# A change to a kernel

A Trainium2 kernel in raw Bass. Each change is traced through the code before it is run; then its result is given, and at the end why.

## The inputs

From the reference program:

~~~python
D_MODEL = 1024
BATCH = 1
SEQ = 256
DEPTH = 2
DEC_BATCH = 1
DEC_SEQ = 64
PAST_LEN = 128
CHUNK = 64
Q_BLOCK = 128
EPS = 1e-6
ROPE_THETA = 10000.0
H_A = 4
DK_A = 48
DV_A = 96
GATE_RANK = 16
GATE_TAU = 16.0
W_B = 256
CONV_W = 3
H_C = 4
D_C = 48
DV_C = 2 * D_C
MIX_WIDTH = H_A * DV_A + W_B + H_C * DV_C
IN_SIZES = (H_A * DK_A, H_A * DK_A, H_A * DV_A, GATE_RANK, H_A * DV_A,
            W_B, W_B, W_B, H_C * 2 * D_C, H_C * 2 * D_C, H_C * DV_C)
N_IN = sum(IN_SIZES)
D_FF = 2816
N_EXPERTS = 8
TOP_K = 2
D_FF_E = 3584
N_DENSE = (DEPTH + 1) // 2
N_MOE = DEPTH // 2
kernel_name = 'hymba_gla_conv_diffattn_streaming_step'
F32 = jnp.float32
_drawn_inputs = setup_inputs
def setup_inputs(seed: int = 0) -> dict:
    key = jax.random.key(seed)
    it = iter(list(jax.random.split(key, 32)))
    def nrm(shape, scale):
        return jax.random.normal(next(it), shape, F32) * scale
    def gain(shape):
        return 1.0 + 0.02 * jax.random.normal(next(it), shape, F32)
    return {
        'x_prompt': nrm((BATCH, SEQ, D_MODEL), 1.0),
        'x_sample': nrm((DEC_BATCH, DEC_SEQ, D_MODEL), 1.0),
        'state_gla': nrm((DEPTH, DEC_BATCH, H_A, DK_A, DV_A), 0.5),
        'state_conv': nrm((DEPTH, DEC_BATCH, CONV_W - 1, W_B), 1.0),
        'cache_k': nrm((DEPTH, DEC_BATCH, PAST_LEN, H_C, 2, D_C), 1.0),
        'cache_v': nrm((DEPTH, DEC_BATCH, PAST_LEN, H_C, DV_C), 1.0),
        'g_mix': gain((DEPTH, D_MODEL)),
        'w_in': nrm((DEPTH, D_MODEL, N_IN), D_MODEL ** -0.5),
        'w_g2': nrm((DEPTH, GATE_RANK, H_A * DK_A), GATE_RANK ** -0.5),
        'b_g2': nrm((DEPTH, H_A * DK_A), 0.1),
        'g_gla': gain((DEPTH, DV_A)),
        'w_conv': nrm((DEPTH, CONV_W, W_B), CONV_W ** -0.5),
        'g_q': gain((DEPTH, D_C)),
        'g_k': gain((DEPTH, D_C)),
        'lambda_q1': nrm((DEPTH, D_C), 0.1),
        'lambda_k1': nrm((DEPTH, D_C), 0.1),
        'lambda_q2': nrm((DEPTH, D_C), 0.1),
        'lambda_k2': nrm((DEPTH, D_C), 0.1),
        'g_sub': gain((DEPTH, DV_C)),
        'w_out': nrm((DEPTH, MIX_WIDTH, D_MODEL), MIX_WIDTH ** -0.5),
        'g_ffn': gain((DEPTH, D_MODEL)),
        'ffn_w_gate': nrm((N_DENSE, D_MODEL, D_FF), D_MODEL ** -0.5),
        'ffn_w_up': nrm((N_DENSE, D_MODEL, D_FF), D_MODEL ** -0.5),
        'ffn_w_down': nrm((N_DENSE, D_FF, D_MODEL), D_FF ** -0.5),
        'w_router': nrm((N_MOE, D_MODEL, N_EXPERTS), D_MODEL ** -0.5),
        'moe_w_gate': nrm((N_MOE, N_EXPERTS, D_MODEL, D_FF_E), D_MODEL ** -0.5),
        'moe_w_up': nrm((N_MOE, N_EXPERTS, D_MODEL, D_FF_E), D_MODEL ** -0.5),
        'moe_w_down': nrm((N_MOE, N_EXPERTS, D_FF_E, D_MODEL), D_FF_E ** -0.5),
    }
def setup_inputs(seed=0):
    import zlib
    import numpy as np
    out = dict(_drawn_inputs(seed))
    spreads = {}
    factors = {'g_gla': 8.863, 'g_sub': 4.133, 'g_ffn': 3.105}
    for name, (base, spread) in spreads.items():
        noise = np.random.default_rng([zlib.crc32(name.encode()), seed]).standard_normal(out[name].shape)
        drawn = base * np.exp(spread * noise) if base else spread * noise
        out[name] = jnp.asarray(drawn.astype(out[name].dtype))
    for name, factor in factors.items():
        out[name] = (out[name] * factor).astype(out[name].dtype)
    return out
~~~

## The kernel

This version passes the check below. Parts that the changes do not touch are left out, as marked.

~~~python
from contextlib import ExitStack
import numpy as np
import concourse.bass as bass
from concourse import mybir
F32 = mybir.dt.float32
FR = mybir.dt.float32r
BF = mybir.dt.bfloat16
I32 = mybir.dt.int32
U32 = mybir.dt.uint32
ALU = mybir.AluOpType
ACT = mybir.ActivationFunctionType
AX_X = mybir.AxisListType.X
P = 128
D = 1024
KB = D // P
SEQ, DEC, PAST = 256, 64, 128
T = SEQ + DEC
TILES = [(0, 128), (128, 128), (256, 64)]
NT = len(TILES)
CH = 64
CHUNKS = [(0, 0), (0, 64), (1, 0), (1, 64), (2, 0)]
H = 4
# ... lines 23 to 26 left out
DEPTH = 2
EPS = 1e-6
# ... lines 29 to 35 left out
LAM0 = [0.8 - 0.6 * float(np.exp(-0.3 * l)) for l in range(DEPTH)]
# ... lines 37 to 49 left out
RING = 3
# ... lines 51 to 58 left out
for _l in range(DEPTH):
# ... lines 60 to 116 left out
FILL = [("vc", 2), ("va", 0), ("va", 1), ("va", 2), ("bb", 0), ("bb", 1), ("cb", 0), ("cb", 1), ("hb", 0), ("hb", 1), ("ra", 0), ("ra", 1)]
Q_FILL = 12
JOBS = {r: [] for r in "CTSOD"}
# ... lines 120 to 130 stand in the diff
            JOBS["T"].append(("at", _l, _n - 2))
        if _n in (0, 1):
            JOBS["T"] += [("tok", "vc", _l, _n + 1), ("qt", _l, _n + 1)]
        if _n in (2, 3, 4):
            JOBS["T"] += [("tok", "va", _l, _n - 2), ("kd", _l, _n - 2)]
# ... lines 136 to 142 stand in the diff
    if _l == 0:
        JOBS["D"] += [("ss", 1), ("R", 1)]
        for _f in range(FB):
            JOBS["C"].append(("g", _f))
            JOBS["T"].append(("u", _f))
        for _o in range(KB):
            JOBS[DN_RING[_o]].append(("dT", _o))
JOBS["S"] += [("xk", t, 0) for t in range(NT)]
JOBS["C"] += [("xk", t, 1) for t in range(NT)]
JOBS["D"] += [("lg",), ("lgr",), ("own",)]
JOBS["T"] += [("rk",), ("cnt",)]
class PsumRing:
    def __init__(self, banks, jobs, full, free):
        self.banks, self.full, self.free = banks, full, free
        self.n = {j: i for i, j in enumerate(jobs)}
        assert len(self.n) == len(jobs)
        self.count = len(jobs)
    def bank(self, job):
        return self.banks[self.n[job] % len(self.banks)]
    def begin(self, pe, job):
        n = self.n[job]
        if n >= len(self.banks):
            pe.wait_ge(self.free, n - len(self.banks) + 1)
        return self.bank(job)
    def filled(self, job):
        return self.n[job] + 1
    emptied = filled
class Steps:
    def __init__(self, eng, sem):
        self.eng, self.sem, self.n = eng, sem, 0
    def __call__(self, ins):
        self.wait(self.mark(ins))
    def mark(self, ins):
        ins.then_inc(self.sem, 1)
        self.n += 1
        return self.n
    def wait(self, n):
        self.eng.wait_ge(self.sem, n)
def build(nc, A, O):
# ... lines 182 to 184 left out
    with ExitStack() as ctx:
        def sb(name, shape, dt=F32, stack=ctx):
            return stack.enter_context(nc.sbuf_tensor(name, shape, dt))
        def sem(name):
            return ctx.enter_context(nc.semaphore(name))
# ... lines 190 to 194 left out
        RC = PsumRing(banks[0:2], JOBS["C"], sem("C_full"), sem("C_free"))
        RT = PsumRing(banks[2:4], JOBS["T"], sem("T_full"), sem("T_free"))
        RS = PsumRing(banks[4:6], JOBS["S"], sem("S_full"), sem("S_free"))
        RO = PsumRing(banks[6:7], JOBS["O"], sem("O_full"), sem("O_free"))
        RD = PsumRing(banks[7:8], JOBS["D"], sem("D_full"), sem("D_free"))
        RING_OF = {"C": RC, "T": RT, "S": RS, "O": RO, "D": RD}
        layers = ExitStack()
        xT_lo = sb("xT_lo", [P, KB, T], FR, layers)
# ... lines 203 to 205 left out
        before = ExitStack()
# ... lines 207 to 218 left out
        pcol = sb("pcol", [P, 60])
# ... lines 220 to 225 left out
        var = sb("var", [P, DEPTH + 1, NT])
# ... lines 227 to 232 left out
        def C(name, rows=P):
# ... lines 234 to 238 left out
        def gcol(norm):
            at = (norm % 2) * 16 + (norm // 2) * 8
            return pcol[:, at:at + 8]
# ... lines 242 to 252 left out
        xhat = sb("xhat", [P, NT, D], F32, front)
        xR = sb("xR", [P, KB, T], F32, front)
        xT_hi = sb("xT_hi", [P, KB, T], FR, front)
# ... lines 256 to 262 left out
        att = sb("att", [P, NT, H, CH], F32, front)
# ... lines 264 to 276 left out
        y_rows = ExitStack()
        sb("below_y_lo", [P, 10 * T], F32, y_rows)
        y_lo = sb("y_lo", [P, KB, T], FR, y_rows)
        y_rows.close()
        gla = mb("gla", [P, 9, 2, T])
        qr, kr, cum, d1, z, e1, ed, eb, qb = [gla[:, i] for i in range(9)]
        eq, ek = z, e1
        glaf = gla[:].rearrange("p i r n -> p (i r n)")
        sraT = glaf[:, 0:3 * T].rearrange("p (k n) -> p k n", k=3)
# ... lines 286 to 291 stand in the diff
        kdn = mb("kdn", [P, NT, 2, P])
        sq = mb("sq", [P, 2, H * DV])
        t1 = mb("t1", [P, 8 * DK])
# ... lines 295 to 364 left out
        loop_only = ExitStack()
        hmT_lo = sb("hmT_lo", [P, FEB, P], FR, loop_only)
        loop_only.close()
        def raw_piece(i):
            s = PSLOT[i % PR]
            return raw[:, s * PIECE:(s + 1) * PIECE]
# ... lines 371 to 377 stand in the diff
        hi_ready, lo_ready, piece_used, th_ready = sem("hi_ready"), sem("lo_ready"), sem("piece_used"), sem("th_ready")
        cut_hi_ready, cut_lo_ready, cut_used, hT_ready = sem("cut_hi_ready"), sem("cut_lo_ready"), sem("cut_used"), sem("hT_ready")
        xhi_ready, xlo_ready = sem("xhi_ready"), sem("xlo_ready")
        sqx_ready, acc_ready, var_ready, rstd_ready, diag_ready = (
            sem("sqx_ready"), sem("acc_ready"), sem("var_ready"), sem("rstd_ready"), sem("diag_ready"))
        gain_ready, tables_ready, lam_exp = sem("gain_ready"), sem("tables_ready"), sem("lam_exp")
        rows_sq, ss_ready, rs_ready = sem("rows_sq"), sem("ss_ready"), sem("rs_ready")
        sq_ready = sem("sq_ready")
        ln_ready, d_ready, exps_ready, gk_ready, qb_ready = sem("ln_ready"), sem("d_ready"), sem("exps_ready"), sem("gk_ready"), sem("qb_ready")
        qk_normed, rope_ready = sem("qk_normed"), sem("rope_ready")
        yb_ready = sem("yb_ready")
        y_normed, yc2_ready = sem("y_normed"), sem("yc2_ready")
        sra_ready, ya_gated, silu_ready, yhi_ready, ylo_ready = sem("sra_ready"), sem("ya_gated"), sem("silu_ready"), sem("yhi_ready"), sem("ylo_ready")
        nm_ready, ratio_ready, am_ready = sem("nm_ready"), sem("ratio_ready"), sem("am_ready")
        k_out, v_out, st_out, cv_out = sem("k_out"), sem("v_out"), sem("st_out"), sem("cv_out")
        hx_out, gate_in, gate_out, M_ready = sem("hx_out"), sem("gate_in"), sem("gate_out"), sem("M_ready")
        G_ready, own_ready, tags_ready, idx_ready, pairs_ready = sem("G_ready"), sem("own_ready"), sem("tags_ready"), sem("idx_ready"), sem("pairs_ready")
        lgT_ready, x0_full, x0_left, x0_right, table_zero, table_out, table_in = sem("lgT_ready"), sem("x0_full"), sem("x0_left"), sem("x0_right"), sem("table_zero"), sem("table_out"), sem("table_in")
        idc_ready, isc_ready, xg_in, rows_out, masks_ready, now_ready = sem("idc_ready"), sem("isc_ready"), sem("xg_in"), sem("rows_out"), sem("masks_ready"), sem("now_ready")
        g_free, u_free = sem("g_free"), sem("u_free")
        t_full, t_free, y_free = sem("t_full"), sem("t_free"), sem("y_free")
        pe_step, dve_step, act_step, pool_step = sem("pe_step"), sem("dve_step"), sem("act_step"), sem("pool_step")
# ... lines 400 to 407 left out
        def wait_cut_used(eng, q):
            c = CUTS[q]
            if c[2] in ("wo", "d"):
                if is_last_row_cut(c):
                    R, job = (RING_OF[WO_RING[4 * c[4] + 3]], ("wo", c[3], 4 * c[4] + 3)) if c[2] == "wo" else \
                        (RING_OF[DN_RING[4 * c[3] + 3]], ("dT", 4 * c[3] + 3))
                    eng.wait_ge(R.full, R.filled(job))
                else:
                    eng.wait_ge(cut_used, ROW_CUTS.index(q) + 1)
            else:
                R = RT if c[2] == "u" else RC
                eng.wait_ge(R.full, R.filled(c[2:]))
# ... lines 420 to 433 left out
        def norm_end(i, o):
            R, job = [(RING_OF[XT_RING[o]], ("xt", o)), (RING_OF[WO_RING[o]], ("wo", 0, o)),
                      (RING_OF[DN_RING[o]], ("dT", o)), (RING_OF[WO_RING[o]], ("wo", 1, o))][i]
            return R, job
# ... lines 438 to 443 left out
        def _(sp):
            def cols(w, a, n):
                return w[:, a:a + n].rearrange("(k p) n -> p k n", p=P)
            def source(u):
# ... lines 448 to 450 left out
                if kind == "d":
                    n = min(4, FB - 4 * u[2])
                    return A["ffn_w_down"][0, 512 * u[2]:512 * u[2] + P * n, 512 * u[1]:512 * u[1] + 512].rearrange("(b p) n -> p b n", p=P), (n, 512)
                if kind == "wo":
                    return A["w_out"][u[1], 512 * u[3]:512 * u[3] + 512, 512 * u[2]:512 * u[2] + 512].rearrange("(b p) n -> p b n", p=P), (4, 512)
                return cols(A["w_in"][u[1]], u[2], u[3]), (KB, u[3])
            sp.wait_ge(prow_zero, 1)
            sp.dma_start(prow[0:16, :], A["g_mix"].rearrange("l (k p) -> (l k) p", p=P)).then_inc(prow_in, 16)
            sp.dma_start(prow[16:32, :], A["g_ffn"].rearrange("l (k p) -> (l k) p", p=P)).then_inc(prow_in, 16)
# ... lines 460 to 474 stand in the diff
                        sp.dma_start(wga[:, l], A["w_in"][l, :, GA:GA + GR].rearrange("(k p) n -> p k n", p=P)).then_inc(wga_in, 16)
                src, (b, w) = source(u)
                if n >= RING:
                    sp.wait_ge(cut_lo_ready, LAST_CUT[n - RING] + 1)
                sp.dma_start(ring[:, n % RING, 0:b * w].rearrange("p (b n) -> p b n", b=b), src).then_inc(ring_full[n % RING], 16)
            wg_v = A["moe_w_gate"][0].rearrange("e (k p) n -> e p k n", p=P)
            wu_v = A["moe_w_up"][0].rearrange("e (k p) n -> e p k n", p=P)
            wd_v = A["moe_w_down"][0].rearrange("e (c p b) n -> e c p b n", b=4, p=P)
            def pair(e, first, begin=False):
                for i in range(2 * NP):
                    h, q = divmod(i, NP)
                    j, half = q // 2, q % 2
                    if begin and i < PR:
                        if i == 0:
                            sp.wait_ge(rope_ready, 6 * DEPTH)
                            sp.wait_ge(RT.full, RT.filled(("tok", "va", 1, 2)))
                        elif i <= RING:
                            sp.wait_ge(cut_lo_ready, LAST_CUT[len(UNITS) - RING + i - 1] + 1)
                        elif i == RING + 1:
                            R, job = norm_end(3, KB - 1)
                            sp.wait_ge(R.full, R.filled(job))
                    else:
                        sp.wait_ge(lo_ready, first + (i + 1))
# ... lines 498 to 504 left out
                    sp.dma_start(raw_piece(i).rearrange("p (k n) -> p k n", k=src.shape[1]), src).then_inc(piece_full[i % PR], 16)
            for ip in range(NE // 2):
                pair(ip * 2, ip * (2 * NP), ip == 0)
            sp.wait_ge(pairs_ready, 1)
# ... lines 509 to 513 left out
        def _(pool):
            step = Steps(pool, pool_step)
            nc.gpsimd.memset(half_neg[:], -0.5).then_inc(pool_zero, 1)
# ... lines 517 to 520 left out
            def rsqrt_scores(slot, rows, t):
# ... lines 522 to 524 left out
                step(nc.gpsimd.tensor_scalar(e, e, EPS, None, ALU.mult))
                step(nc.gpsimd.tensor_scalar(v, v, 1.0 / DV, None, ALU.mult))
                step(nc.gpsimd.tensor_tensor(v, v, e, ALU.add))
                nc.gpsimd.tensor_tensor(r, v, half_neg[0:rows, 0:H], ALU.pow).then_inc(rs_ready, 1)
            def scaled(slot, rows, groups, a, done):
                pool.wait_ge(rs_ready, slot + 1)
                a = a.rearrange("p (g d) -> p g d", g=groups)
# ... lines 532 to 546 stand in the diff
            for l in range(DEPTH):
                for r in range(2):
                    pool.dma_start(wg2[DK:HW, l, r, :].rearrange("g (h d) -> g h d", d=HW)[:, :, 0:DK],
                                   A["w_g2"][l].rearrange("g (r h d) -> g r h d", r=2, h=2)[:, r]).then_inc(w_small, 16)
            pool.dma_start(wr[:], A["w_router"][0].rearrange("(k p) n -> p k n", p=P)).then_inc(w_small, 16)
            for tile in (att[:], S[:], up[:], pkr[:]):
                nc.gpsimd.memset(tile, 0.0).then_inc(pool_zero, 1)
            pool.wait_ge(pool_zero, 5)
            def loads(l):
                pool.dma_start(pkr[:, :, 0:DK], A["cache_k"][l, 0].rearrange("t h c d -> t (h c) d")).then_inc(past_in, 16)
                pool.dma_start(pv[:], A["cache_v"][l, 0].rearrange("t h d -> t (h d)")).then_inc(past_in, 16)
                for h in range(2):
                    pool.dma_start(S[HW * h:HW * h + DK, 5], A["state_gla"][l, 0].rearrange("(r h) d e -> h d r e", h=2)[h]).then_inc(s0_in, 16)
# ... lines 560 to 574 stand in the diff
                    g = bq[:, w, l, :]
                    nc.gpsimd.tensor_tensor(CG[:, l, w], cc, g.unsqueeze(1).to_broadcast([P, NT, DK]), ALU.mult)
                    nc.gpsimd.tensor_tensor(SG[:, l, w, :, 0:hd], ssn[:, :, 0:hd], g[:, hd:DK].unsqueeze(1).to_broadcast([P, NT, hd]), ALU.mult)
                    last = nc.gpsimd.tensor_tensor(SG[:, l, w, :, hd:DK], ssn[:, :, hd:DK], g[:, 0:hd].unsqueeze(1).to_broadcast([P, NT, hd]), ALU.mult)
                last.then_inc(tables_ready, 1)
            pool.dma_start(table.rearrange("(p n) c -> p (n c)", p=P), A["const"][:, CONST_W:CONST_W + MAXB * NE * 4]).then_inc(table_zero, 16)
            nc.gpsimd.tensor_copy(tri_bf[:], C("tri")).then_inc(masks_ready, 1)
# ... lines 582 to 587 stand in the diff
                    dst = (k_p[l, 0, P * t:P * t + P] if t < 2 else k_s[l, 0]).rearrange("t h c d -> t (h c) d")
                    pool.dma_start(dst, krope[0:TILES[t][1], t, :, 0:DK]).then_inc(k_out, 16)
            def history_out(l):
# ... lines 591 to 643 left out
            pool.dma_start(y_s[0], x[0:DEC, 2, :]).then_inc(rows_out, 16)
# ... lines 645 to 667 left out
            def add_rows(n):
# ... lines 669 to 674 left out
                pool.indirect_dma_start(out=y_p[0], out_offset=bass.IndirectOffsetOnAxis(ap=isc_p[:, 0:1], axis=0), in_=ye[:], in_offset=None,
                                        bounds_check=SEQ - 1, oob_is_err=False, compute_op=ALU.add).then_inc(rows_out, 16)
                pool.indirect_dma_start(out=y_s[0], out_offset=bass.IndirectOffsetOnAxis(ap=isc_s[:, 0:1], axis=0), in_=ye[:], in_offset=None,
                                        bounds_check=DEC - 1, oob_is_err=False, compute_op=ALU.add).then_inc(rows_out, 16)
# ... lines 679 to 687 left out
        def _(act):
            step = Steps(act, act_step)
            hs_n = [0]
            act.dma_start(ident, A["const"][:, 0:P]).then_inc(ident_in, 16)
            act.dma_start(xhat[:, 0:2, :], A["x_prompt"][0].rearrange("(t p) d -> p t d", p=P)).then_inc(x_in, 16)
            act.dma_start(xhat[0:DEC, 2, :], A["x_sample"][0]).then_inc(x_in, 16)
            act.dma_start(ring[:, 0, 0:SLOT].rearrange("p (b n) -> p b n", b=KB),
                          A["w_in"][0][:, KC:KC + 256].rearrange("(k p) n -> p k n", p=P)).then_inc(ring_full[0], 16)
            at = 0
            for name in ("g_q", "g_k", "lambda_q1", "lambda_k1", "lambda_q2", "lambda_k2"):
                n = DEPTH * A[name].shape[1]
                act.dma_start(brow[0:1, at:at + n], A[name].rearrange("l d -> (l d)").unsqueeze(0)).then_inc(brow_in, 16)
                at += n
            def hi(q):
                if q >= len(CUTS):
                    return
                u, j, kind = CUTS[q][0:3]
                if j == 0:
                    act.wait_ge(ring_full[u % RING], 16 * (u // RING + 1))
                if q >= CR:
                    wait_cut_used(act, q - CR)
                if kind in ("qa", "ka"):
                    out = split_cut(cut_hi, q)
                    if CUTS[q][2:] == ("qa", CUTS[q][3], 0):
                        act.wait_ge(wga_in, 16 * DEPTH)
                        nc.scalar.copy(out[:, :, DK:HW], wga[:, CUTS[q][3]])
                    nc.scalar.copy(by_pair(out)[:, :, :, 0:DK], raw_cut(q)).then_inc(cut_hi_ready, 1)
                else:
# ... lines 716 to 741 stand in the diff
            def lambdas():
                act.wait_ge(lam_exp, 1)
                nc.scalar.activation(lamt[:], lamt[:], ACT.Exp).then_inc(lam_exp, 1)
            for l in range(DEPTH):
                q0 = KC0[l]
                def squares(src, rows):
# ... lines 748 to 751 left out
                    nc.scalar.activation(sq[0:rows, n % 2, :], src, ACT.Square).then_inc(sq_ready, 1)
                def rows_copy(name, c, out):
                    act.wait_ge(RT.full, RT.filled(("tok", name, l, c)))
# ... lines 755 to 758 left out
                def squares_of(name, rowsof):
                    act.wait_ge(RT.free, RT.emptied(("tok", name, l, 2)))
                    for t, (t0, rows) in enumerate(TILES):
                        squares(rowsof[0:rows, t], rows)
                def copy_t(job, out, in_):
                    act.wait_ge(RT.full, RT.filled(job))
                    nc.scalar.copy(out, in_).then_inc(RT.free, 1)
# ... lines 766 to 768 left out
                def squares_oa(t):
                    rows = TILES[t][1]
                    b = RD.bank(("oa", l, t))[0:rows, 0:H * DV]
                    act.wait_ge(RD.full, RD.filled(("oa", l, t)))
# ... lines 773 to 775 left out
                    nc.scalar.copy(Ya[0:rows, t], b).then_inc(RD.free, 1)
                def squares_oc(t):
                    rows = TILES[t][1]
                    act.wait_ge(RO.full, RO.filled(("oc", l, t)))
                    squares(RO.bank(("oc", l, t))[0:rows, 0:384], rows)
                    nc.scalar.copy(Yc[0:rows, t], RO.bank(("oc", l, t))[0:rows, 0:384]).then_inc(RO.free, 1)
# ... lines 782 to 784 left out
                def probs(n):
# ... lines 786 to 791 left out
                    for c in range(2):
                        last = nc.scalar.activation(pe_[0:rows, n % 2, c, 0:keys], s[0:rows, c, 0:keys], ACT.Exp, bias=nm[0:rows, n % 2, c:c + 1],
                                                    accum_out=sm1[0:rows, n % 2:n % 2 + 1] if c else sm0[0:rows, t, h:h + 1])
                    last.then_inc(RS.free, 1)
                def probs_T(m):
                    t = m // H
                    rows = TILES[t][1]
                    act.wait_ge(RT.full, RT.filled(("at", l, m)))
                    b = RT.bank(("at", l, m)).rearrange("p (k n) -> p k n", k=4)
                    if t < 2:
                        nc.scalar.copy(aT[:, m % 2, 0:t + 1, :], b[:, 0:t + 1, :]).then_inc(RT.free, 1)
                    else:
                        nc.scalar.copy(aT[:, m % 2, 0, 0:rows], b[:, 0, 0:rows])
# ... lines 805 to 818 stand in the diff
                hi(q0 + 7)
                rows_copy("qc", 0, qrow)
                hi(q0 + 8)
                rows_copy("qc", 1, qrow)
                hi(q0 + 9)
                rows_copy("qc", 2, qrow)
                squares_of("qc", qrow)
                hi(q0 + 10)
                copy_t(("pk", l), pkT[:], RT.bank(("pk", l)).rearrange("p (h n) -> p h n", h=H))
# ... lines 828 to 830 left out
                act.wait_ge(RD.free, RD.emptied(("gl", l, 1)))
# ... lines 832 to 842 left out
                for n in range(HEADS):
# ... lines 844 to 860 left out
                    if n == 1:
# ... lines 862 to 864 left out
                        act.wait_ge(RT.free, RT.emptied(("tok", "vc", l, 2)))
                        act.dma_start(v_p[l, 0].rearrange("(t p) h d -> p t (h d)", p=P), vc[:, 0:2]).then_inc(v_out, 16)
                        act.dma_start(v_s[l, 0].rearrange("t h d -> t (h d)"), vc[0:DEC, 2]).then_inc(v_out, 16)
# ... lines 868 to 875 left out
                def y_high(k):
                    act.wait_ge(ya_gated, NT * l + k + 1)
                    nc.scalar.copy(y_hi[:, k, :], sraT[:, k]).then_inc(yhi_ready, 1)
# ... lines 879 to 888 left out
                nc.scalar.copy(y_hi[:, 3:5, :], yb).then_inc(yhi_ready, 1)
                squares_oc(2)
                y_high(2)
                act.wait_ge(gain_ready, DEPTH)
                for t, (t0, rows) in enumerate(TILES):
                    act.wait_ge(RC.full, RC.filled(("yc", l, t)))
# ... lines 895 to 946 left out
            def piece_hi(i):
                return nc.scalar.copy(split_hi[:, i % SR, :], raw_piece(i)).then_inc(hi_ready, 1)
# ... lines 949 to 951 left out
            def x_copy(R, t, half):
                t0, rows = TILES[t]
                act.wait_ge(R.full, R.filled(("xk", t, half)))
                c = slice(512 * half, 512 * half + 512)
                nc.scalar.copy(x[0:rows, t, c], R.bank(("xk", t, half))[0:rows, :]).then_inc(R.free, 1)
            def row_squares(t):
# ... lines 958 to 961 left out
                nc.scalar.activation(hs[0:rows].rearrange("p m n -> p (m n)"), x[0:rows, t, :], ACT.Square,
                                     accum_out=small_ss[0:rows, rs_slot(1, "end", t), 0:1]).then_inc(rows_sq, 1)
# ... lines 964 to 991 left out
            nc.scalar.copy(xg[:, 0:512], banks[0][:]).then_inc(x0_left, 1)
# ... lines 993 to 996 left out
            def y_copy(ip, h):
# ... lines 998 to 1000 left out
                nc.scalar.activation(ye[:, 512:1024], banks[7][:], ACT.Copy, scale=now_w[:, h % 2, 1:2]).then_inc(y_free, 1)
            def experts(count, ip, done):
                for i in range(done, count * NP):
# ... lines 1004 to 1007 left out
                    if q == 2:
                        if done and h == 1:
                            act.wait_ge(idx_ready, 1)
                        nc.scalar.copy(now_w[:, h % 2], slots[:, bass.ds(ip * 2 + h, 1), 1:3].rearrange("p n w -> p (n w)")).then_inc(now_ready, 1)
                    if q == SR - 1:
                        y_copy(ip, h - 1)
                    if q in SILU_AT:
# ... lines 1015 to 1018 left out
                        for j in ms:
                            m = FC * h + j
                            act.wait_ge(u_free, ip * (2 * FC) + max(m, 1))
                            nc.scalar.activation(hs[:, m % 2, :], banks[m % 2][:], ACT.Silu, scale=now_w[:, h % 2, 0:1]).then_inc(g_free, 1)
                    if q in HT_AT:
# ... lines 1024 to 1026 left out
                        nc.scalar.copy(hmT_hi[:, 4 * j:4 * j + 4, :].rearrange("p b n -> p (b n)"), tb[n % 2][:]).then_inc(th_ready, 1)
# ... lines 1028 to 1038 left out
            act.wait_ge(cv_out, 16 * 4 * DEPTH)
            act.wait_ge(hx_out, 16 * NT)
        @block.vector
# ... lines 1042 to 1047 stand in the diff
                    return
                kind, l = CUTS[q][2], CUTS[q][3]
                dve.wait_ge(cut_hi_ready, q + 1)
                if kind in ("qa", "ka"):
                    out, high = split_cut(cut_lo, q), split_cut(cut_hi, q).bitcast(F32)
                    if kind == "qa" and CUTS[q][4] == 0:
                        V.tensor_tensor(out[:, :, DK:HW], wga[:, l], high[:, :, DK:HW], ALU.subtract)
                    V.tensor_tensor(by_pair(out)[:, :, :, 0:DK], raw_cut(q), by_pair(high)[:, :, :, 0:DK], ALU.subtract).then_inc(cut_lo_ready, 1)
                else:
                    V.tensor_tensor(split_cut(cut_lo, q), raw_cut(q), split_cut(cut_hi, q).bitcast(F32), ALU.subtract).then_inc(cut_lo_ready, 1)
            def residual(i, o):
# ... lines 1059 to 1070 stand in the diff
                for o in range(o0 + 1, o0 + 4):
# ... lines 1072 to 1077 stand in the diff
                V.tensor_scalar(var[:, i, 0:2], b[:, 0:2], 1.0 / D, EPS, ALU.mult, ALU.add).then_inc(var_ready, 1)
                V.tensor_scalar(var[0:DEC, i, 2:3], b[0:DEC, 2:3], 1.0 / D, EPS, ALU.mult, ALU.add).then_inc(RD.free, 1)
            def diagonal(i):
# ... lines 1081 to 1084 left out
            def R_copy(i):
                dve.wait_ge(RD.full, RD.filled(("R", i)))
                V.tensor_copy(Rb[:], RD.bank(("R", i))[:, 0:T]).then_inc(RD.free, 1)
                dve.wait_ge(RD.free, RD.emptied(("R", i)))
            def sum_squares(l, what, t, rows, groups):
                n = ss_count(l, what, t)
# ... lines 1091 to 1106 stand in the diff
                V.tensor_tensor(lp[:, 0], bl[:, 0], bl[:, 1], ALU.mult)
                step(V.tensor_tensor(lp[:, 1], bl[:, 2], bl[:, 3], ALU.mult))
                V.tensor_reduce(lamt[:], lp, AX_X, ALU.add).then_inc(lam_exp, 1)
            def neg_lambdas():
                dve.wait_ge(lam_exp, 2)
                step(V.tensor_tensor(neglam[:], lamt[:, 1], lamt[:, 0], ALU.subtract))
                for l in range(DEPTH):
                    step(V.tensor_scalar(neglam[:, l:l + 1], neglam[:, l:l + 1], -LAM0[l], None, ALU.add))
            for l in range(DEPTH):
# ... lines 1116 to 1118 left out
                def to_rows(job):
                    i = through.index(job)
                    if i >= 2:
                        dve.wait_ge(RT.full, RT.filled(("tok", through[i - 2][0], l, through[i - 2][2])))
                    dve.wait_ge(RC.full, RC.filled(job))
                    V.tensor_copy(fT[:, i % 2], RC.bank(job)[:, 0:T]).then_inc(RC.free, 1)
                def by_R(job, out, R):
                    dve.wait_ge(RC.full, RC.filled(job))
                    V.tensor_tensor(out, RC.bank(job)[:, 0:T], R, ALU.mult).then_inc(RC.free, 1)
                def rope(what, t):
# ... lines 1129 to 1144 left out
                    V.tensor_tensor(out[0:rows, t, :, 0:DK], a, b, ALU.add).then_inc(rope_ready, 1)
                    dve.wait_ge(rope_ready, n)
                def gate_logits(r):
                    dve.wait_ge(RD.full, RD.filled(("gl", l, r)))
                    V.tensor_scalar(z[:, r], RD.bank(("gl", l, r))[:, 0:T], bg2(l, r), None, ALU.add).then_inc(RD.free, 1)
                def queries(r):
                    job = ("qa", l, r)
                    dve.wait_ge(RC.full, RC.filled(job))
# ... lines 1153 to 1168 left out
                    V.tensor_tensor(ed, ed, kr, ALU.mult).then_inc(gk_ready, 1)
                def decayed_pairs():
                    dve.wait_ge(exps_ready, 4 * l + 3)
# ... lines 1172 to 1183 stand in the diff
                to_rows(("qc", l, 0))
                lo(q0 + 6)
                to_rows(("qc", l, 1))
                for t, (t0, rows) in enumerate(TILES):
                    sum_squares(l, "kc", t, rows, 8)
# ... lines 1189 to 1191 left out
                to_rows(("qc", l, 2))
# ... lines 1193 to 1217 left out
                def history(b):
                    job = ("hb", l, b)
                    dve.wait_ge(RC.full, RC.filled(job))
                    if b == 0:
                        dve.wait_ge(RC.free, RC.emptied(("cb", l, 1)))
                        dve.wait_ge(pool_zero, 5)
# ... lines 1224 to 1237 left out
                def causal(i):
                    job = ("att", l, i)
                    dve.wait_ge(RD.full, RD.filled(job))
# ... lines 1241 to 1246 left out
                def state(i):
                    job = ("U", l, i)
                    dve.wait_ge(RD.full, RD.filled(job))
# ... lines 1250 to 1267 left out
                def most(n):
                    t = n // H
                    rows, keys = TILES[t][1], [128, 256, 192][t]
                    dve.wait_ge(RS.full, RS.filled(("s", l, n)))
# ... lines 1272 to 1444 left out
                V.tensor_scalar(tags[:, :, k, 0], C("tok")[:, 0:NT], 1.0, None, ALU.add)
# ... lines 1446 to 1513 left out
            V.tensor_scalar(npair[0:1, 0:1], cntm[0:1, 3:4], float(NE // 2), None, ALU.add).then_inc(pairs_ready, 1)
# ... lines 1515 to 1525 left out
            def own_weights():
                dve.wait_ge(RD.full, RD.filled(("own",)))
                V.tensor_copy(now_w[:, 0], RD.bank(("own",))[:, 0:2]).then_inc(now_ready, 1)
# ... lines 1529 to 1561 left out
        def _(pe):
            TE = nc.tensor
            step = Steps(pe, pe_step)
            def mm(out, lhsT, rhs, start, stop):
                return TE.matmul(out, lhsT, rhs, start=start, stop=stop)
            def tr(out, in_, rows):
                return TE.transpose(out, in_, ident[0:rows, 0:rows])
# ... lines 1569 to 1573 left out
            def features(R, job, norm=None):
                q = QN[job]
                pe.wait_ge(cut_lo_ready, q + 1)
                b = R.begin(pe, job)[:, 0:T]
                for k in range(KB):
                    if norm is not None:
                        pe.wait_ge(xlo_ready, KB * norm + k + 1)
                    last = three(q, b, k, 0, xT_hi[:, k, :], xT_lo[:, k, :], k == 0, k == KB - 1)
                last.then_inc(R.full, 1)
            def rows_cut(q, rings, jobs, c, i0, last_cut, hi, lo, low_ready, between=None):
# ... lines 1584 to 1597 left out
                else:
# ... lines 1599 to 1601 left out
                        if i == 0 and between is not None:
                            between()
# ... lines 1604 to 1610 stand in the diff
            def spread_rstd(i):
                b = RD.begin(pe, ("R", i))
                pe.wait_ge(diag_ready, i + 1)
# ... lines 1614 to 1619 stand in the diff
            pe.wait_ge(x_in, 32)
            for k in range(KB):
                R, job = norm_end(0, k)
                b = R.begin(pe, job)
                for t, (t0, rows) in enumerate(TILES):
                    last = tr(b[:, t0:t0 + rows], xhat[0:rows, t, P * k:P * k + P], rows)
                last.then_inc(R.full, 1)
            for l in range(DEPTH):
                through = [("kc", l, c) for c in range(3)] + [("qc", l, c) for c in range(3)] + \
                    [("vc", l, c) for c in range(3)] + [("va", l, c) for c in range(3)]
                def rows_T(name, c):
# ... lines 1631 to 1633 left out
                    for t, (t0, rows) in enumerate(TILES):
                        last = tr(b[0:rows, P * t:P * t + P], fT[:, through.index(job) % 2, t0:t0 + rows], P)
                    last.then_inc(RT.full, 1)
                def heads_T(job, t, src):
                    rows = TILES[t][1]
                    b = RT.begin(pe, job)
                    for h in range(H):
                        last = tr(b[:, 128 * h:128 * h + rows], src[0:rows, 2 * h:2 * h + 2, :].rearrange("p c d -> p (c d)"), rows)
                    last.then_inc(RT.full, 1)
                def gate_logits(r):
# ... lines 1644 to 1661 stand in the diff
                rows_T("qc", 0)
                spread_rstd(2 * l)
                features(RC, ("qc", l, 2))
                rows_T("qc", 1)
                features(RC, ("qa", l, 0))
                rows_T("qc", 2)
                features(RC, ("qa", l, 1))
# ... lines 1669 to 2015 left out
    for t, (t0, rows) in enumerate(TILES):
# ... lines 2017 to 2042 left out
~~~

## The check

Each version is built for the chip and then run in the instruction-level simulator with its race detector on. The run must end, and the outputs must be finite and agree with the reference within bounds. A version can fail by a data race, a semaphore race, a deadlock, NaN or inf, wrong values, a read of memory that it has not written, or a refusal by the build. The simulator fills memory that was never written with NaN and refuses most reads of bytes that still belong to an earlier tile. The race detector takes semaphore waits and drains, with what follows from them, as order. Queue order serves between TensorE's matmuls and transposes, except in the row-tile case below; on another engine it does not order a compute instruction's write after an earlier compute instruction's read, whatever the distance. It also counts as data races, when nothing orders them, two engines on one PSUM bank and 32-partition quadrant, reads included; two matmuls from different row tiles of one tiling mode into one bank and quadrant; and two Pool instructions in which different Q7 cores both read or both write the same 16 partitions, the cores being counted from each operand's start partition. A wait on an engine's compute instruction covers its earlier compute instructions. Most reads of SBUF or PSUM bytes last written under another tensor's name are refused, padding included.

## Change 1, to the kernel above

~~~diff
--- before.py
+++ after.py
@@ -120,11 +120,12 @@
 JOBS["T"] += [("par",)]
 for _k in range(KB):
     JOBS[XT_RING[_k]].append(("xt", _k))
-JOBS["T"] += [("par2",), ("bcast", 0), ("bcast", 1)]
+JOBS["T"] += [("bcast", 0), ("bcast", 1)]
 for _l in range(DEPTH):
     JOBS["C"] += [c[2:] for c in CUTS[KC0[_l]:KC0[_l] + N_IN]]
     JOBS["C"] += [("yc", _l, t) for t in range(NT)]
-    JOBS["T"] += [("tok", "kc", _l, c) for c in range(3)] + [("tok", "qc", _l, c) for c in range(3)]
+    JOBS["T"] += [("tok", "kc", _l, 0), ("tok", "kc", _l, 1)] + [("par2",)] * (_l == 0) + [("tok", "kc", _l, 2)]
+    JOBS["T"] += [("tok", "qc", _l, c) for c in range(3)]
     JOBS["T"] += [("pk", _l), ("kt", _l, 0), ("kt", _l, 1), ("kt", _l, 2), ("tok", "vc", _l, 0), ("qt", _l, 0)]
     for _n in range(HEADS + 2):
         if _n >= 2:
@@ -136,7 +137,7 @@
     JOBS["T"].append(("ya", _l, 2))
     JOBS["S"] += [("s", _l, n) for n in range(HEADS)] + [("ya", _l, 0), ("ya", _l, 1)]
     JOBS["O"] += [("oc", _l, t) for t in range(NT)]
-    JOBS["D"] += [("ss", 2 * _l), ("R", 2 * _l), ("gl", _l, 0), ("gl", _l, 1), ("att", _l, 0), ("att", _l, 1)]
+    JOBS["D"] += [("ss", 2 * _l)] * _l + [("R", 2 * _l), ("gl", _l, 0), ("gl", _l, 1), ("att", _l, 0), ("att", _l, 1)]
     JOBS["D"] += [("U", _l, 0), ("U", _l, 1), ("oa", _l, 2), ("oa", _l, 0), ("oa", _l, 1), ("U", _l, 2)]
     for _o in range(KB):
         JOBS[WO_RING[_o]].append(("wo", _l, _o))
@@ -286,6 +287,9 @@
         bbs = glaf[:, 4 * T:6 * T].rearrange("p (b n) -> p b n", b=2)
         yv = glaf[:, 6 * T:6 * T + 2 * (T + 2)].rearrange("p (b n) -> p b n", b=2)
         brow, prow, prow2 = glaf[0:1, 0:576], glaf[0:48, 960:960 + P], glaf[0:12, 960 + P:960 + 2 * P]
+        warm_ = ExitStack()
+        warm = sb("warm", [P, 512], BF, warm_)
+        warm_.close()
         pe_ = mb("pe", [P, 2, 2, 256])
         am = mb("am", [P, 2, 256])
         aT = mb("aT", [P, 2, 2, P])
@@ -371,7 +375,7 @@
         ident_in, const_in, prow_in, brow_in, x_in, w_small = sem("ident_in"), sem("const_in"), sem("prow_in"), sem("brow_in"), sem("x_in"), sem("w_small")
         gains_in = sem("gains_in")
         wga_in, wr_ready = sem("wga_in"), sem("wr_ready")
-        prow_zero, wg2_zero, pool_zero = sem("prow_zero"), sem("wg2_zero"), sem("pool_zero")
+        prow_zero, wg2_zero, pool_zero, warm_zero, x_squared = sem("prow_zero"), sem("wg2_zero"), sem("pool_zero"), sem("warm_zero"), sem("x_squared")
         past_in, hist_in, s0_in = sem("past_in"), sem("hist_in"), sem("s0_in")
         ring_full = [sem(f"ring_full{i}") for i in range(RING)]
         piece_full = [sem(f"piece_full{i}") for i in range(PR)]
@@ -460,15 +464,18 @@
             sp.dma_start(prow[32:44, :], A["w_conv"].rearrange("l j (b p) -> (l j b) p", p=P)).then_inc(prow_in, 16)
             sp.dma_start(prow[44:48, :].rearrange("r (h d) -> r h d", d=HW)[:, :, 0:DK],
                          A["b_g2"].rearrange("l (r h d) -> (l r) h d", r=2, h=2)).then_inc(prow_in, 16)
-            for w, name in enumerate(("g_gla", "g_sub")):
-                for k, a, b, d in ((0, 0, 96, 0), (0, 96, 128, 0), (1, 0, 64, 32), (1, 64, 128, 0), (2, 0, 32, 64), (2, 32, 128, 0)):
-                    for l in range(DEPTH):
-                        r = 6 * w + 3 * l + k
-                        sp.dma_start(prow2[r:r + 1, a:b], A[name][l:l + 1, d:d + b - a]).then_inc(gains_in, 16)
+            def head_gains():
+                for w, name in enumerate(("g_gla", "g_sub")):
+                    for k, a, b, d in ((0, 0, 96, 0), (0, 96, 128, 0), (1, 0, 64, 32), (1, 64, 128, 0), (2, 0, 32, 64), (2, 32, 128, 0)):
+                        for l in range(DEPTH):
+                            r = 6 * w + 3 * l + k
+                            sp.dma_start(prow2[r:r + 1, a:b], A[name][l:l + 1, d:d + b - a]).then_inc(gains_in, 16)
             for n, u in enumerate(UNITS):
                 if n == 0:
                     sp.wait_ge(x_in, 32)
                     continue
+                if n == RING:
+                    head_gains()
                 if n == 2:
                     sp.dma_start(const[:, P:CONST_W], A["const"][:, P:CONST_W]).then_inc(const_in, 16)
                     for l in range(DEPTH):
@@ -532,15 +539,17 @@
                 nc.gpsimd.tensor_tensor(a, a, small_rs[0:rows, slot, 0:groups].unsqueeze(2).to_broadcast([rows, groups, 384 // groups]),
                                         ALU.mult).then_inc(done, 1)
             def add_squares(i, o):
-                pool.wait_ge(sqx_ready, KB * i + o + 1)
+                n = KB * (i - 1) + o
+                pool.wait_ge(sqx_ready, n + 1)
                 if o == 0:
                     nc.gpsimd.tensor_copy(acc[:], sqx[:, 0]).then_inc(acc_ready, 1)
                 else:
-                    pool.wait_ge(acc_ready, KB * i + o)
+                    pool.wait_ge(acc_ready, n)
                     nc.gpsimd.tensor_tensor(acc[:], acc[:], sqx[:, o % 2], ALU.add).then_inc(acc_ready, 1)
             def feature_rstd(i):
-                pool.wait_ge(var_ready, i + 1)
-                pool.wait_ge(RD.free, RD.emptied(("ss", i)))
+                pool.wait_ge(var_ready, i + 2)
+                if i:
+                    pool.wait_ge(RD.free, RD.emptied(("ss", i)))
                 nc.gpsimd.tensor_tensor(rstd[:, i, 0:2], var[:, i, 0:2], half_neg[:, 0:2], ALU.pow).then_inc(rstd_ready, 1)
                 nc.gpsimd.tensor_tensor(rstd[0:DEC, i, 2:3], var[0:DEC, i, 2:3], half_neg[0:DEC, 0:1], ALU.pow).then_inc(rstd_ready, 1)
             step(nc.gpsimd.memset(wg2[:], 0.0))
@@ -560,15 +569,11 @@
                 for b in range(2):
                     with nc.allow_non_contiguous_dma(reason="two columns of history"):
                         pool.dma_start(up[:, b, SEQ + 2:SEQ + 4], A["state_conv"][l, 0, :, b * P:b * P + P].rearrange("j p -> p j")).then_inc(hist_in, 16)
-            for o in range(KB):
-                add_squares(0, o)
             feature_rstd(0)
             loads(0)
             pool.wait_ge(const_in, 16)
             pool.wait_ge(RT.free, RT.emptied(("bcast", 1)))
             hd = DK // 2
-            for l in range(DEPTH):
-                nc.gpsimd.tensor_scalar(pcol[:, 54 + 3 * l:57 + 3 * l], pcol[:, 54 + 3 * l:57 + 3 * l], 1.0 - LAM0[l], None, ALU.mult).then_inc(gain_ready, 1)
             step(nc.gpsimd.tensor_scalar(bq[:, 0], bq[:, 0], SC, None, ALU.mult))
             for l in range(DEPTH):
                 for w in range(2):
@@ -582,6 +587,9 @@
             nc.gpsimd.tensor_copy(ones_bf[:], C("ones")).then_inc(masks_ready, 1)
             pool.wait_ge(w_small, 16 * 5)
             nc.gpsimd.tensor_tensor(wr[:], wr[:], gcol(3).unsqueeze(2).to_broadcast([P, KB, NE]), ALU.mult).then_inc(wr_ready, 1)
+            pool.wait_ge(RT.free, RT.emptied(("par2",)))
+            for l in range(DEPTH):
+                nc.gpsimd.tensor_scalar(pcol[:, 54 + 3 * l:57 + 3 * l], pcol[:, 54 + 3 * l:57 + 3 * l], 1.0 - LAM0[l], None, ALU.mult).then_inc(gain_ready, 1)
             def keys_out(l):
                 for t in range(NT):
                     pool.wait_ge(rope_ready, 6 * l + t + 1)
@@ -716,26 +724,39 @@
                     nc.scalar.copy(split_cut(cut_hi, q), raw_cut(q)).then_inc(cut_hi_ready, 1)
             def x_hi(i, o):
                 R, job = norm_end(i, o)
+                if i == 0:
+                    act.wait_ge(R.full, R.filled(job))
+                    nc.scalar.activation(xT_hi[:, o, :], R.bank(job)[:, 0:T], ACT.Copy, scale=gcol(i)[:, o:o + 1]).then_inc(xhi_ready, 1)
+                    return
                 act.wait_ge(R.free, R.emptied(job))
                 nc.scalar.activation(xT_hi[:, o, :], xR[:, o, :], ACT.Copy, scale=gcol(i)[:, o:o + 1]).then_inc(xhi_ready, 1)
             def x_square(i, o):
                 R, job = norm_end(i, o)
                 act.wait_ge(R.free, R.emptied(job))
-                if KB * i + o >= 2:
-                    act.wait_ge(acc_ready, KB * i + o - 1)
+                n = KB * (i - 1) + o
+                if n >= 2:
+                    act.wait_ge(acc_ready, n - 1)
                 nc.scalar.activation(sqx[:, o % 2], xR[:, o, :], ACT.Square).then_inc(sqx_ready, 1)
             act.wait_ge(RT.full, RT.filled(("par",)))
             nc.scalar.copy(pcol[:, 0:48], RT.bank(("par",))[:, 0:48]).then_inc(RT.free, 1)
             act.wait_ge(RT.free, RT.emptied(("par",)))
+            def token_squares(t):
+                rows = TILES[t][1]
+                if t:
+                    act.wait_ge(x_squared, t)
+                nc.scalar.activation(glaf[0:rows, 2048:2048 + D], xhat[0:rows, t, :], ACT.Square, accum_out=var[0:rows, 0, t:t + 1]).then_inc(x_squared, 1)
+            for o in range(4):
+                x_hi(0, o)
             hi(0)
-            for o in range(KB):
+            for o in range(4, 6):
                 x_hi(0, o)
-                x_square(0, o)
-                if o == 4:
-                    hi(1)
+            hi(1)
+            for o in range(6, KB):
+                x_hi(0, o)
             hi(2)
-            act.wait_ge(RT.full, RT.filled(("par2",)))
-            nc.scalar.copy(pcol[:, 48:60], RT.bank(("par2",))[:, 0:12]).then_inc(RT.free, 1)
+            for t in range(NT):
+                token_squares(t)
+            hi(3)
             for i in range(2):
                 act.wait_ge(RT.full, RT.filled(("bcast", i)))
                 nc.scalar.copy(bc[:, 288 * i:288 * i + 288], RT.bank(("bcast", i))[:, 0:288]).then_inc(RT.free, 1)
@@ -805,14 +826,18 @@
                         nc.scalar.copy(aT[0:DEC, m % 2, 1, 0:rows], b[0:DEC, 1, 0:rows]).then_inc(RT.free, 1)
                 def decay_exp(out, in_, scale):
                     nc.scalar.activation(out, in_, ACT.Exp, scale=scale).then_inc(exps_ready, 1)
-                hi(q0 + 3)
                 if l == 0:
                     lambdas()
+                else:
+                    hi(q0 + 3)
                 hi(q0 + 4)
                 act.wait_ge(rstd_ready, 4 * l + 2)
                 rows_copy("kc", 0, krow)
                 hi(q0 + 5)
                 rows_copy("kc", 1, krow)
+                if l == 0:
+                    act.wait_ge(RT.full, RT.filled(("par2",)))
+                    nc.scalar.copy(pcol[:, 48:60], RT.bank(("par2",))[:, 0:12]).then_inc(RT.free, 1)
                 hi(q0 + 6)
                 rows_copy("kc", 2, krow)
                 squares_of("kc", krow)
@@ -1042,6 +1067,7 @@
         def _(dve):
             step = Steps(dve, dve_step)
             V = nc.vector
+            V.memset(warm[:], 0.0).then_inc(warm_zero, 1)
             V.memset(prow, 0.0).then_inc(prow_zero, 1)
             def lo(q):
                 if q >= len(CUTS):
@@ -1059,12 +1085,14 @@
                 R, job = norm_end(i, o)
                 dve.wait_ge(R.full, R.filled(job))
                 if i == 0:
+                    dve.wait_ge(xhi_ready, o + 1)
                     V.tensor_copy(xR[:, o, :], R.bank(job)[:, 0:T]).then_inc(R.free, 1)
                 else:
                     V.tensor_tensor(xR[:, o, :], xR[:, o, :], R.bank(job)[:, 0:T], ALU.add).then_inc(R.free, 1)
             def x_lo(i, o):
                 dve.wait_ge(xhi_ready, KB * i + o + 1)
-                V.scalar_tensor_tensor(out=xT_lo[:, o, :], in0=xR[:, o, :], scalar=gcol(i)[:, o:o + 1],
+                R, job = norm_end(i, o)
+                V.scalar_tensor_tensor(out=xT_lo[:, o, :], in0=xR[:, o, :] if i else R.bank(job)[:, 0:T], scalar=gcol(i)[:, o:o + 1],
                                        in1=xT_hi[:, o, :].bitcast(F32), op0=ALU.mult, op1=ALU.subtract).then_inc(xlo_ready, 1)
             def x_next(i, o0):
                 residual(i, o0)
@@ -1072,6 +1100,10 @@
                     residual(i, o)
                     x_lo(i, o - 1)
                 x_lo(i, o0 + 3)
+            def token_var():
+                dve.wait_ge(x_squared, NT)
+                V.tensor_scalar(var[:, 0, 0:2], var[:, 0, 0:2], 1.0 / D, EPS, ALU.mult, ALU.add).then_inc(var_ready, 1)
+                V.tensor_scalar(var[0:DEC, 0, 2:3], var[0:DEC, 0, 2:3], 1.0 / D, EPS, ALU.mult, ALU.add).then_inc(var_ready, 1)
             def feature_var(i):
                 dve.wait_ge(RD.full, RD.filled(("ss", i)))
                 b = RD.bank(("ss", i))
@@ -1091,16 +1123,19 @@
                 dve.wait_ge(sq_ready, n)
                 V.tensor_reduce(small_ss[0:rows, rs_slot(l, what, t), 0:groups],
                                 sq[0:rows, (n - 1) % 2, :].rearrange("p (g d) -> p g d", g=groups), AX_X, ALU.add).then_inc(ss_ready, 1)
+            dve.wait_ge(RT.free, RT.emptied(("par",)))
+            x_lo(0, 0)
             residual(0, 0)
-            dve.wait_ge(RT.free, RT.emptied(("par",)))
+            for o in range(1, 4):
+                x_lo(0, o)
             lo(0)
-            for o in range(1, KB):
-                residual(0, o)
-                x_lo(0, o - 1)
-                if o == 5:
-                    lo(1)
-            x_lo(0, KB - 1)
-            lo(2)
+            for o in range(4, 6):
+                x_lo(0, o)
+            lo(1)
+            for o in range(6, KB):
+                x_lo(0, o)
+            residual(0, 2)
+            residual(0, 1)
             def lambdas():
                 lp = t1[:, 0:4 * DK].rearrange("p (v l d) -> p v l d", v=2, l=DEPTH)
                 dve.wait_ge(RT.free, RT.emptied(("bcast", 1)))
@@ -1172,12 +1207,20 @@
                     V.tensor_tensor(eq, eq, qr, ALU.mult)
                     V.tensor_tensor(ek, ek, kr, ALU.mult).then_inc(gk_ready, 1)
                 to_rows(("kc", l, 0))
+                if l == 0:
+                    residual(0, 3)
+                    lo(q0 + 2)
+                    token_var()
                 lo(q0 + 3)
+                to_rows(("kc", l, 1))
                 if l == 0:
                     lambdas()
-                to_rows(("kc", l, 1))
                 lo(q0 + 4)
-                feature_var(2 * l)
+                if l:
+                    feature_var(2 * l)
+                else:
+                    for o in range(4, KB):
+                        residual(0, o)
                 to_rows(("kc", l, 2))
                 lo(q0 + 5)
                 diagonal(2 * l)
@@ -1604,7 +1647,7 @@
                     last.then_inc(cut_used, 1)
             def square_sums(i):
                 b = RD.begin(pe, ("ss", i))
-                pe.wait_ge(acc_ready, KB * (i + 1))
+                pe.wait_ge(acc_ready, KB * i)
                 for t, (t0, rows) in enumerate(TILES):
                     last = mm(b[0:rows, t:t + 1], acc[:, t0:t0 + rows], C("ones")[:, 0:1], True, True)
                 last.then_inc(RD.full, 1)
@@ -1614,6 +1657,11 @@
                 for t, (t0, rows) in enumerate(TILES):
                     last = mm(b[:, t0:t0 + rows], C("ones", rows), diag[0:rows, t0:t0 + rows], True, True)
                 last.then_inc(RD.full, 1)
+            def warm_up(count):
+                for _ in range(count):
+                    mm(RD.bank(("xt", KB - 1))[:], warm[:, 0:P], warm[:], True, True)
+            pe.wait_ge(warm_zero, 1)
+            warm_up(20)
             pe.wait_ge(ident_in, 16)
             pe.wait_ge(prow_in, 64)
             tr(RT.begin(pe, ("par",))[:, 0:48], prow, 48).then_inc(RT.full, 1)
@@ -1644,18 +1692,20 @@
                     pe.wait_ge(RC.free, RC.emptied(("qa", l, 0)))
                     mm(RD.begin(pe, ("gl", l, r))[:, 0:T], wg2[:, l, r, :], qr[0:HW, 0, :], True, True).then_inc(RD.full, 1)
                 features(RC, ("kc", l, 0), 2 * l)
+                features(RC, ("kc", l, 1))
                 if l == 0:
-                    pe.wait_ge(gains_in, 16 * 24)
-                    tr(RT.begin(pe, ("par2",))[:, 0:12], prow2, 12).then_inc(RT.full, 1)
                     pe.wait_ge(const_in, 16)
                     pe.wait_ge(brow_in, 16 * 6)
                     for i in range(2):
                         mm(RT.begin(pe, ("bcast", i))[:, 0:288], C("ones", 1), brow[0:1, 288 * i:288 * i + 288], True, True).then_inc(RT.full, 1)
-                features(RC, ("kc", l, 1))
                 rows_T("kc", 0)
-                square_sums(2 * l)
+                if l:
+                    square_sums(2 * l)
                 features(RC, ("kc", l, 2))
                 rows_T("kc", 1)
+                if l == 0:
+                    pe.wait_ge(gains_in, 16 * 24)
+                    tr(RT.begin(pe, ("par2",))[:, 0:12], prow2, 12).then_inc(RT.full, 1)
                 features(RC, ("qc", l, 0))
                 rows_T("kc", 2)
                 features(RC, ("qc", l, 1))
~~~

### Trace

**Step 1: the diff, hunk by hunk.**
- JOBS["T"]: `("par2",)` leaves the place before the bcasts and goes between kc1 and kc2 of layer 0.
- JOBS["D"]: `("ss", 0)` vanishes, since `[..] * _l` is empty at 0.
- `warm`: a bf16 [128, 512] tensor, closed at once, so its bytes are reused by a later allocation.
- Semaphores: `warm_zero` and `x_squared` are added.
- SP: the 24 gain DMAs into `prow2` move to n == RING.
- Pool: `add_squares(0, o)` goes, counts are rebased by KB, `var_ready` thresholds become i + 2, and the `pcol[:, 54:60]` scaling moves later behind par2.
- ACT: `x_hi(0, o)` reads PSUM. `token_squares` writes `glaf[.., 2048:3072]` and `var[:, 0, t]`. `hi(3)` and the par2 copy move.
- DVE: a memset of `warm` is added, `x_lo(0, o)` reads PSUM, residuals are deferred and reordered to 0, 2, 1, 3, 4..7, and `token_var` is new.
- PE: 20 warm matmuls are added, bcast moves after kc1, par2 after `rows_T("kc", 1)`, and `square_sums(0)` is dropped.

**Step 2: warm.** `V.memset(warm[:], 0.0).then_inc(warm_zero, 1)` is followed by `pe.wait_ge(warm_zero, 1)`, so the operands are written under their own name before the reads. The operands are bf16 [128,128] and [128,512], and the output is 512 fp32 columns, one bank. That bank is 7, the only bank of RD; the job lookup needs ("xt", 7) in JOBS["D"], and `XT_RING` is left out. The later transpose into bank 7 is also TensorE, so queue order serves. The next tensor over those bytes is probably `pe_`, written by ACT only after `RS.full`, a PE increment later than the warm matmuls. Nothing fails here on the printed lines.

**Step 3: token_squares.** Floats 2048..3071 of `glaf` lie in d1 (1920..2559) and z (2560..3199). brow ends at 576 and prow2 at 1216, so neither is hit. The three ACT writes to the same junk area chain through `act.wait_ge(x_squared, t)`. DVE takes `x_squared >= 3` in `token_var` before any DVE write of z in `gate_logits`. `var_ready` reaches 2 from token_var, and Pool waits 0 + 2. For i = 1 the single increment in `feature_var` gives 3 = i + 2. The D ring has no ss 0, and the free wait is guarded by `if i`. Counts agree.

**Step 4: squares for i >= 1.** n = 8(i-1)+o starts at 0; Pool waits `sqx_ready` n+1, ACT waits `acc_ready` n-1 from n = 2, and PE waits 8i. For i=1, o=7: n=7, the sum makes acc_ready 8, and PE waits 8. Consistent.

**Step 5: par2.** All 24 gains DMAs are issued by SP before its unit-3 load, so `gains_in` 384 arrives without PE help. PE reaches the transpose after rows_T kc1; prow2 lies in `kr`, whose first write waits on a later RC job. ACT frees T in the order kc0, kc1, par2, kc2, matching JOBS["T"]. The gain scaling follows `RT.emptied(("par2",))`. This closes.

**Step 6: PSUM reads of x_hi and x_lo.** `x_lo` waits `xhi_ready >= o+1`, so ACT is off that bank before DVE reads it. One PSUM operand (in0) and one SBUF operand (in1) is legal. residual(0, o) comes later on DVE than x_lo(0, o), so its free covers x_lo's read. All eight xt jobs stay resident while the x_lo run, except that residual(0,0) is early.

**Step 7: which ring each xt uses.** `XT_RING` is left out, but the printed code narrows it. Banks number C 2, T 2, S 2, O 1, D 1, eight in all; bank 2 of T is used first by par, which ACT frees early. DVE frees only xt0 before the other x_lo, so eight resident tiles need practically all eight banks, and D holds xt7 from step 2. DVE's `lambdas()` waits for bcast1 before residuals 4..7, so a T tile among 4..7 would hang: bcast1 would wait for it. T's two tiles therefore lie in 0..3, and so, with the frees ordered 0, 2, 1, 3, the fitting choice is C = {0, 2}, T = {1, 3}.

**Step 8: the T ring's waits, by hand.** par n=0 in bank 2, xt1 n=1 in bank 3, xt3 n=2 in bank 2, bcast0 n=3 in bank 3, bcast1 n=4 in bank 2. `begin` waits `self.free >= n - 2 + 1`: bcast0 waits 2, bcast1 waits 3. Intended increments for 3: par (ACT), xt1 (DVE), xt3 (DVE). Can another increment stand in for xt3's? ACT runs `act.wait_ge(RT.full, RT.filled(("bcast", 0)))`, then copies and does `.then_inc(RT.free, 1)`. That is a fourth candidate, on a different engine.

**Step 9: is xt3's free ordered before bcast0's free?** DVE issues residual(0,3) only after `to_rows(("kc", l, 0))`, that is after RC.full of kc0. PE goes on from kc0 through kc1, whose waits are `cut_lo_ready` 2 (lo(1), earlier on DVE) and `RC.free >= 2` (xt0 and xt2). Then come const_in, brow_in and bcast0 with `RT.free >= 2` (par and xt1). None depends on residual(0,3). ACT between holds hi(2), token_squares and hi(3); hi's printed waits are ring_full and PE's RC.full, not DVE's residual.

So par + xt1 + bcast0 can make 3 while xt3 is still to be copied from bank 2 into `xR`. PE would then write bcast1 over bank 2. Before the change, kc0 waited for xlo_ready up to 8, and DVE had issued every residual by x_lo(0,7), so PE had all xt frees behind it at this wait. The deferral removes that order.

**Step 10: other assignments.** If T held only xt3, bcast1 would be n=3 waiting for 2, again met by par + bcast0. If C held {0, 3}, kc1's wait for 2 would be met by kc0's own free in to_rows, before residual(0,3). The finding holds under each.

**Step 11: deadlock look.** DVE: to_rows kc0 needs kc0 only; residual 3 lets bcast1 go; lambdas follows; ACT frees bcasts before waiting `lam_exp`; residual 7 precedes R0. No cycle.

**Step 12: weighing.** In likely timing kc1's matmuls are long enough for residual(0,3) to finish first, so values would be right, but the detector needs order. The wait of bcast1 on T_free at 3 can be met by increments from DVE or ACT, unordered with each other. A semaphore race is forecast, with a PSUM data race on bank 2 as the consequence and second candidate. The remaining doubt is the unseen `XT_RING`.

Verdict before the run: it fails with a semaphore race (chance of passing: 22 in 100).

### Result

The version failed with a semaphore race.

~~~text
SemaphoreRace: Activation (I-2017) increments semaphore 103:T_free from 3 to 4 and is not ordered after PE (I-7689)'s wait for it >= 3, which can be met by DVE (I-4728) (incremented it to 3) and also by this update: on hardware the wait may pass after either.
~~~

## Trying a fix

Steps 8 and 9 found this fault. T_free >= 3 is PE's `begin` wait for ("bcast", 1); DVE I-4728 is `residual(0, 3)`, and Activation I-2017, 3 to 4, is the free of ("bcast", 0). That free must come after every free of the jobs before ("bcast", 0).

~~~diff
--- before.py
+++ after.py
@@ -758,4 +758,5 @@
                 token_squares(t)
             hi(3)
+            act.wait_ge(RT.free, RT.emptied(("bcast", 0)) - 1)
             for i in range(2):
                 act.wait_ge(RT.full, RT.filled(("bcast", i)))
~~~

ACT now frees ("bcast", 0) only after par and both xt tiles of T are freed, so PE's count of 3 has one meaning. The new wait needs only DVE's path through kc0 and `residual(0, 3)`, and PE reaches kc0 without the bcasts, so no cycle shows. From there on ACT frees the T jobs in order as far as printed, and all early C frees are DVE's. What remains is a fault hidden behind the first, in the left-out placement of `warm` or `XT_RING`. Chance of passing: 82 in 100.

The patched version passed the check.

The run confirms that the added wait on ACT removes the race and brings no deadlock or wrong value in the check; the patched version was not run on a chip. It cures the fault: ACT's copies and frees of the bcasts, and what follows them on ACT, now come after DVE's `residual(0, 3)`. It gives up the overlap of ACT's bcast copies with that residual. The try's "must come after every free" is stricter than the rule, since an order after PE's wait would also do. A wait for 3 on `RT.free` in PE before it fills bcast 0 could serve too. Two xt jobs in T is a guess at `XT_RING`.

## Why change 1 failed

The rule behind the message: an increment that a wait for a count did not count, but by which the wait can also be met, must be ordered after that wait or after the increments it counted. ACT's free of bcast 0 was ordered after neither. Formerly kc 0 waited for every `xlo_ready`, after all residuals on DVE. A chip could be harmed, since the semaphore counts without naming the incrementer, and the engines are unsynchronized except by semaphores, as the Trainium skill's architecture page states.

The trace in hindsight. The forecast was right. Steps 8 and 9 decided it: the wait for 3, the substitute increment on ACT, and the missing edge to `residual(0, 3)`. Recounted, n = 4 with two banks gives 3; that holds. Step 10's "kc1's wait for 2 would be met by kc0's own free" is true of the case it supposes, C holding xt0 and xt3. But both of those frees are DVE's, so that case would be a data race on a C bank and not this race on `T_free`; "The finding holds under each" is too wide there. Step 7 rested on the left-out `XT_RING`, and its "practically all eight banks" was inference; the message's numbers fit its choice of T, but the added wait names no xt job and so does not confirm it. Step 7's reason for the hang, "bcast1 would wait for it", is false: with a T tile among 4..7, par, the other xt tile and ACT's free of bcast 0 would still make 3 and let bcast 1 pass. The hang would come in DVE's `lambdas()`, whose wait for 5 needs the free of that tile, which DVE would give only later. The patched version's pass agrees with step 11's no-deadlock reading and with steps 2 to 6 in the check.

To carry over. When a copy that frees a ring slot is moved later on one engine and another engine frees later slots of the same ring through the same counting semaphore, check for each wait on that semaphore that every increment it does not count is ordered either after the wait or after the increments it counts, the moved one among them.
